# A change to a kernel

A Trainium2 kernel in Tile. Each change is traced through the code before it is run; then its result is given, and at the end why.

## The inputs

From the reference program:

~~~python
D_MODEL = 1024
BATCH = 1
SEQ = 512
DEPTH = 1
GLA_HEADS = 4
GLA_DK = D_MODEL // 8
GLA_DV = D_MODEL // 4
GLA_RANK = 16
GLA_TAU = 16.0
GLA_CHUNK = 64
SWA_HEADS = 16
SWA_KV_HEADS = 2
SWA_HEAD_DIM = 64
SWA_WINDOW = 128
ROPE_DIM = SWA_HEAD_DIM // 4
ROPE_THETA = 500000.0
D_FF = -((-8 * D_MODEL) // (3 * 256)) * 256
GLA_QK = GLA_HEADS * GLA_DK
GLA_V = GLA_HEADS * GLA_DV
SWA_Q = SWA_HEADS * SWA_HEAD_DIM
SWA_KV = SWA_KV_HEADS * SWA_HEAD_DIM
SPLIT_SIZES = (GLA_QK, GLA_QK, GLA_V, GLA_V, GLA_RANK, SWA_Q, SWA_KV, SWA_KV, D_MODEL, D_MODEL)
D_IN = sum(SPLIT_SIZES)
SPLIT_POINTS = tuple(int(s) for s in np.cumsum(SPLIT_SIZES)[:-1])
DEEPNORM_ALPHA = (2.0 * DEPTH) ** 0.25
DEEPNORM_BETA = (8.0 * DEPTH) ** -0.25
LN_EPS = 1e-5
RMS_EPS = 1e-6
kernel_name = 'hybrid_gla_swa_sink_gated_deepnorm'
_drawn_inputs = setup_inputs
def setup_inputs(seed: int = 0) -> dict:
    key = jax.random.key(seed)
    ks = jax.random.split(key, 18)
    f32 = jnp.float32
    L = DEPTH
    def nrm(k, shape, fan_in, scale=1.0):
        return jax.random.normal(k, shape, f32) * (scale * fan_in ** -0.5)
    def gain(k, shape):
        return 1.0 + 0.02 * jax.random.normal(k, shape, f32)
    def bias(k, shape, s=0.02):
        return s * jax.random.normal(k, shape, f32)
    x = jax.random.normal(ks[0], (BATCH, SEQ, D_MODEL), f32)
    offset = jax.random.randint(ks[1], (BATCH, 1), 0, 1024, dtype=jnp.int32)
    positions = offset + jnp.arange(SEQ, dtype=jnp.int32)[None, :]
    return {
        'x': x,
        'positions': positions,
        'w_in': nrm(ks[2], (L, D_MODEL, D_IN), D_MODEL),
        'w_decay_up': nrm(ks[3], (L, GLA_RANK, GLA_QK), GLA_RANK),
        'b_decay': bias(ks[4], (L, GLA_QK), 0.1),
        'gla_norm_g': gain(ks[5], (L, GLA_DV)),
        'w_branch_a': nrm(ks[6], (L, GLA_V, D_MODEL), GLA_V),
        'w_branch_b': nrm(ks[7], (L, SWA_Q, D_MODEL), SWA_Q),
        'sinks': 0.5 * jax.random.normal(ks[8], (L, SWA_HEADS), f32),
        'w_out': nrm(ks[9], (L, D_MODEL, D_MODEL), D_MODEL, DEEPNORM_BETA),
        'ln1_g': gain(ks[10], (L, D_MODEL)),
        'ln1_b': bias(ks[11], (L, D_MODEL)),
        'w_ffn_gate': nrm(ks[12], (L, D_MODEL, D_FF), D_MODEL),
        'w_ffn_up': nrm(ks[13], (L, D_MODEL, D_FF), D_MODEL),
        'w_ffn_down': nrm(ks[14], (L, D_FF, D_MODEL), D_FF, DEEPNORM_BETA),
        'ln2_g': gain(ks[15], (L, D_MODEL)),
        'ln2_b': bias(ks[16], (L, D_MODEL)),
    }
def setup_inputs(seed=0):
    import zlib
    import numpy as np
    out = dict(_drawn_inputs(seed))
    spreads = {}
    factors = {'w_decay_up': 3.239,
     'b_decay': 7.814,
     'gla_norm_g': 22.529,
     'sinks': 200.0,
     'ln1_g': 2.799,
     'ln1_b': 2.708,
     'ln2_g': 23.417,
     'ln2_b': 23.384,
     'w_branch_b': 3.981}
    for name, (base, spread) in spreads.items():
        noise = np.random.default_rng([zlib.crc32(name.encode()), seed]).standard_normal(out[name].shape)
        drawn = base * np.exp(spread * noise) if base else spread * noise
        out[name] = __import__('jax').numpy.asarray(drawn.astype(out[name].dtype))
    for name, factor in factors.items():
        out[name] = (out[name] * factor).astype(out[name].dtype)
    return out
~~~

## The kernel

This version passes the check below.

~~~python
import math
from contextlib import ExitStack, nullcontext
import concourse.bass as bass
import concourse.tile as tile
from concourse import mybir
from concourse.masks import make_identity
from concourse._compat import with_exitstack
F32 = mybir.dt.float32
F32R = mybir.dt.float32r
I32 = mybir.dt.int32
AF = mybir.ActivationFunctionType
ALU = mybir.AluOpType
AX = mybir.AxisListType
P = 128
T = 512
D = 1024
NK = D // P
NT = T // P
FF = 2816
NF = FF // P
RANK = 16
DK = 128
DV = 256
HD = 64
ALPHA = 2.0 ** 0.25
LN_EPS = 1e-5
RMS_EPS = 1e-6
TAU = 16.0
NEG = -3.0e38
C_QA, C_KA, C_VA, C_RA, C_DL = 0, 512, 1024, 2048, 3072
C_QB, C_KB, C_GA, C_GB = 3088, 4112, 4368, 5392
@with_exitstack
def tile_decoder_layer(
    ctx: ExitStack,
    tc: tile.TileContext,
    x: bass.AP,
    positions: bass.AP,
    w_in: bass.AP,
    w_decay_up: bass.AP,
    b_decay: bass.AP,
    gla_norm_g: bass.AP,
    w_branch_a: bass.AP,
    w_branch_b: bass.AP,
    sinks: bass.AP,
    w_out: bass.AP,
    ln1_g: bass.AP,
    ln1_b: bass.AP,
    w_ffn_gate: bass.AP,
    w_ffn_up: bass.AP,
    w_ffn_down: bass.AP,
    ln2_g: bass.AP,
    ln2_b: bass.AP,
    rope: bass.AP,
    out: bass.AP,
):
    nc = tc.nc
    PE, ACT, DVE, POOL = nc.tensor, nc.scalar, nc.vector, nc.gpsimd
    const = ctx.enter_context(tc.tile_pool(name="const", bufs=1))
    pool = ctx.enter_context(tc.tile_pool(name="pool", bufs=1))
    small = ctx.enter_context(tc.tile_pool(name="small", bufs=6))
    psum = ctx.enter_context(tc.tile_pool(name="psum", bufs=4, space=bass.MemoryType.PSUM))
    def big(name):
        return pool.tile([P, NK, T], F32R, tag="big", name=name, bufs=2)
    def hold(name, dt=F32):
        return pool.tile([P, 512], dt, tag="hold", name=name, bufs=44)
    def scratch(name, dt=F32):
        return pool.tile([P, 512], dt, tag="scratch", name=name, bufs=12)
    def stat(name, n):
        return small.tile([P, n], F32, tag=f"st{n}", name=name)
    def ps_mm(name):
        return psum.tile([P, 512], F32, tag="mm", name=name)
    def ps_at(name):
        return psum.tile([P, 512], F32, tag="at", name=name)
    xv, ov = x[0], out[0]
    wi = w_in[0]
    def cols(w, c0, n=256):
        v = w.rearrange("(k p) c -> p k c", p=P)
        return [v[:, k : k + 1024 // n, c0 : c0 + n] for k in range(0, NK, 1024 // n)]
    def rows(w, k0, nk, c0):
        v = w.rearrange("(k p) c -> p k c", p=P)
        return [v[:, k : k + 2, c0 : c0 + 512] for k in range(k0, k0 + nk, 2)]
    units = []
    index = {}
    def plan(key, srcs):
        index[key] = (len(units), len(srcs), srcs[0].shape[2])
        for s in srcs:
            units.append((key, s))
    plan("kv", cols(wi, C_KB))
    for j in range(2):
        plan(("qb", j), cols(wi, C_QB + 256 * j))
    plan(("va", 0), rows(wi, 0, NK, C_VA))
    for j in range(2, 4):
        plan(("qb", j), cols(wi, C_QB + 256 * j))
    plan(("va", 1), rows(wi, 0, NK, C_VA + 512))
    for j in range(2):
        plan(("ka", j), cols(wi, C_KA + 256 * j))
    for j in range(2):
        plan(("qa", j), cols(wi, C_QA + 256 * j))
    for j in range(4):
        plan(("r", j), cols(wi, C_RA + 256 * j))
    for j in range(4):
        plan(("gb", j), cols(wi, C_GB + 256 * j))
    for j in range(4):
        plan(("bb", j), cols(w_branch_b[0], 256 * j))
    for j in range(4):
        plan(("ga", j), cols(wi, C_GA + 256 * j))
    for j in range(4):
        plan(("ba", j), cols(w_branch_a[0], 256 * j))
    for j in range(2):
        plan(("wo", j), rows(w_out[0], 0, NK, 512 * j))
    for j in range(NF // 2):
        plan(("fg", j), cols(w_ffn_gate[0], 256 * j))
        plan(("fu", j), cols(w_ffn_up[0], 256 * j))
    for j in range(2):
        plan(("dn", j), rows(w_ffn_down[0], 0, NF, 512 * j))
    ahead = [3]
    NRAW = 3
    raws, ready = [], []
    def fetch_to(n):
        while len(raws) < min(n, len(units)):
            i = len(raws)
            src = units[i][1]
            raw = pool.tile([P, 1024], F32, tag="raw", name=f"raw{i}", bufs=NRAW)
            nc.sync.dma_start(raw.rearrange("p (a b) -> p a b", b=src.shape[2]), src)
            raws.append(raw)
    def prep_to(n):
        while len(ready) < min(n, len(units)):
            i = len(ready)
            fetch_to(i + 1)
            raw = raws[i]
            if units[i][0] == ("wo", 1):
                parts = [(hold(f"wh{i}_{n}", F32R), hold(f"wl{i}_{n}", F32R), raw[:, 512 * n : 512 * n + 512])
                         for n in range(2)]
            else:
                parts = [(pool.tile([P, 1024], F32R, tag="wh", name=f"wh{i}", bufs=5),
                          pool.tile([P, 1024], F32R, tag="wl", name=f"wl{i}", bufs=5), raw)]
            for wh, wl, src in parts:
                ACT.copy(wh, src)
                DVE.tensor_tensor(wl, src, wh.bitcast(F32), ALU.subtract)
            ready.append([p[0:2] for p in parts])
            fetch_to(i + NRAW)
    def weight(key, k, c0, n):
        first, cnt, width = index[key]
        per = 1024 // width
        i = first + k // per
        prep_to(i + 1 + ahead[0])
        c0 += (k % per) * width
        size = 1024 // len(ready[i])
        wh, wl = ready[i][c0 // size]
        return wh[:, c0 % size : c0 % size + n], wl[:, c0 % size : c0 % size + n]
    ident = const.tile([P, P], F32, tag="ident", name="ident")
    make_identity(nc, ident)
    wd = [hold(f"wd{i}", F32R) for i in range(2)]
    for i in range(2):
        POOL.memset(wd[i].bitcast(F32), 0.0)
    mask = const.tile([P, 2, P], F32, tag="mask", name="mask")
    POOL.memset(mask, 0.0)
    POOL.affine_select(out=mask[:, 0, :], in_=mask[:, 0, :], compare_op=ALU.is_gt, fill=NEG,
                       base=0, pattern=[[1, P]], channel_multiplier=-1)
    POOL.affine_select(out=mask[:, 1, :], in_=mask[:, 1, :], compare_op=ALU.is_ge, fill=NEG,
                       base=0, pattern=[[-1, P]], channel_multiplier=1)
    ones = hold("ones")
    POOL.memset(ones, 1.0)
    POOL.memset(ones.rearrange("p (c t) -> p c t", t=P)[:, :, 0:1], 0.0)
    eps = const.tile([P, 1], F32, tag="eps", name="eps")
    POOL.memset(eps, LN_EPS)
    bdec = const.tile([P, 4], F32, tag="bdec", name="bdec")
    gng = const.tile([P, 2], F32, tag="gng", name="gng")
    sink = const.tile([P, 16], F32, tag="sink", name="sink")
    ropec = const.tile([P, 2], F32, tag="ropec", name="ropec")
    xh, xl = big("xh"), big("xl")
    def split_evac(src, dh, dl):
        a = ACT.copy(dh, src)
        d = DVE.tensor_tensor(dl, src, dh.bitcast(F32), ALU.subtract)
        return a, d
    def transpose_in(src, t, dh, dl, tag):
        ts = slice(t * P, (t + 1) * P)
        for kg in range(2):
            pt = ps_at(f"pt_{tag}{t}_{kg}")
            for kk in range(4):
                PE.transpose(pt[:, kk * P : (kk + 1) * P], src[kg][:, kk * P : (kk + 1) * P], ident)
            ks_ = slice(4 * kg, 4 * kg + 4)
            done = split_evac(pt.rearrange("p (k t) -> p k t", t=P), dh[:, ks_, ts], dl[:, ks_, ts])
        return done
    def load_x(t):
        xr = [scratch(f"x{t}_{i}") for i in range(2)]
        for i in range(2):
            nc.sync.dma_start(xr[i], xv[t * P : (t + 1) * P, i * 512 : (i + 1) * 512])
        return xr
    def feat_tile(ps, key, m, dh, dl, n0=0, n1=T, low_last=False):
        steps = []
        for k in range(NK):
            h, l = weight(key, k, m * P, P)
            steps += [(0, k, h, dh), (0, k, h, dl), (1, k, l, dh)]
        if low_last:
            steps.sort(key=lambda s: s[0])
        for i, (_, k, w, d) in enumerate(steps):
            PE.matmul(ps[:, n0:n1], w, d[k][:, n0:n1] if isinstance(d, list) else d[:, k, n0:n1],
                      start=i == 0, stop=i == 3 * NK - 1)
    nc.scalar.preload_act_table(AF.Sin)
    xr = [load_x(0), load_x(1)]
    fetch_to(2)
    xr += [load_x(2), load_x(3)]
    wraw = scratch("wlow").rearrange("p (k c) -> p k c", k=16)
    nc.sync.dma_start(wraw[:, 0:NK, 0:16], wi[:, C_DL : C_DL + RANK].rearrange("(k p) c -> p k c", p=P))
    fetch_to(3)
    nc.sync.dma_start(ropec, rope)
    posi = scratch("posi", I32)
    nc.sync.dma_start(posi, positions.broadcast_to([P, T]))
    ur = scratch("upraw")
    for i in range(6):
        nc.gpsimd.dma_start(ur[16 * i : 16 * i + 16], w_decay_up[0])
    nc.gpsimd.dma_start(bdec, b_decay[0].rearrange("(h p) -> p h", p=P))
    nc.gpsimd.dma_start(sink, sinks.broadcast_to([P, 16]))
    nc.gpsimd.dma_start(gng, gla_norm_g[0].rearrange("(h p) -> p h", p=P))
    pk, pv, pd = ps_mm("pk"), ps_mm("pv"), ps_mm("pd")
    def low_rank_in(n0, n1):
        for k in range(NK):
            w = wd[k // 4][:, (k % 4) * P : (k % 4 + 1) * P]
            PE.matmul(pd[:, n0:n1], w, xh[:, k, n0:n1], start=k == 0, stop=False)
            PE.matmul(pd[:, n0:n1], w, xl[:, k, n0:n1], start=False, stop=k == NK - 1)
    ahead[0] = 0
    transpose_in(xr[0], 0, xh, xl, "x")
    transpose_in(xr[1], 1, xh, xl, "x")
    prep_to(2)
    feat_tile(pk, "kv", 0, xh, xl, 0, 256, low_last=True)
    feat_tile(pv, "kv", 1, xh, xl, 0, 256, low_last=True)
    for i in range(2):
        w = wd[i].rearrange("p (k c) -> p k c", k=4)
        wr = wraw[:, 4 * i : 4 * i + 4, 0:16]
        ACT.copy(w[:, :, 0:16], wr)
        DVE.tensor_tensor(w[:, :, 16:32], wr, w[:, :, 0:16].bitcast(F32), ALU.subtract)
    transpose_in(xr[2], 2, xh, xl, "x")
    act_last, dve_last = transpose_in(xr[3], 3, xh, xl, "x")
    low_rank_in(0, 256)
    feat_tile(pk, "kv", 0, xh, xl, 256, T)
    ahead[0] = 3
    with tc.issue_after(act_last.ins), tc.issue_after(dve_last.ins):
        prep_to(5)
    feat_tile(pv, "kv", 1, xh, xl, 256, T)
    low_rank_in(256, T)
    rcos, rsin = hold("rcos"), hold("rsin")
    ang, turns = scratch("ang"), scratch("turns")
    magic = 1.5 * 2.0 ** 23
    c1, c2 = 6.25, 0.03125
    c3 = math.floor((2 * math.pi - c1 - c2) * 2 ** 17) / 2 ** 17
    c4 = 2 * math.pi - c1 - c2 - c3
    PI = 3.1415925
    with tc.issue_after(dve_last.ins):
        DVE.tensor_copy(ang, posi)
        DVE.tensor_scalar(ang, ang, ropec[:, 0:1], None, ALU.mult)
        DVE.tensor_scalar(turns, ang, 1.0 / (2 * math.pi), magic, ALU.mult, ALU.add)
        DVE.tensor_scalar(turns, turns, -magic, None, ALU.add)
        for c in (c1, c2, c3, c4):
            DVE.scalar_tensor_tensor(ang, turns, -c, ang, ALU.mult, ALU.add)
        DVE.tensor_scalar(rsin, ang, PI, -PI, ALU.min, ALU.max)
        ACT.activation(rsin, rsin, AF.Sin)
        DVE.tensor_scalar(rsin, rsin, ropec[:, 1:2], None, ALU.mult)
        DVE.tensor_scalar(turns, ang, math.pi / 2, -2 * math.pi, ALU.is_gt, ALU.mult)
        DVE.scalar_tensor_tensor(rcos, ang, math.pi / 2, turns, ALU.add, ALU.add)
        DVE.tensor_scalar(rcos, rcos, PI, -PI, ALU.min, ALU.max)
        ACT.activation(rcos, rcos, AF.Sin)
    swap = [*range(8, 16), *range(0, 8), *range(16, 32)]
    def rotate(ps, name, scale):
        qs = scratch(f"{name}s")
        ACT.mul(qs, ps, scale)
        sh = scratch(f"{name}h")
        DVE.stream_shuffle(sh, qs, swap)
        POOL.tensor_tensor(qs, qs, rcos, ALU.mult)
        POOL.tensor_tensor(sh, sh, rsin, ALU.mult)
        DVE.tensor_tensor(qs, qs, sh, ALU.add)
        return qs
    LO, HI = slice(0, HD), slice(HD, P)
    kph = [hold(f"kph{i}", F32R) for i in range(2)]
    kpl = [hold(f"kpl{i}", F32R) for i in range(2)]
    vtok = hold("vtok")
    kr = rotate(pk, "kr", 1.0)
    for kv, own, oth in ((0, LO, HI), (1, HI, LO)):
        ACT.copy(kph[kv][own], kr[own])
        ACT.copy(kph[kv][oth], kr[own])
        DVE.tensor_tensor(kpl[kv][own], kr[own], kph[kv][own].bitcast(F32), ALU.subtract)
        DVE.tensor_tensor(kpl[kv][oth], kr[own], kph[kv][own].bitcast(F32), ALU.subtract)
    vf = scratch("vf")
    ACT.copy(vf, pv)
    def transpose_v():
        pvt = ps_at("pvt")
        for b in range(NT):
            PE.transpose(pvt[:, b * P : (b + 1) * P], vf[:, b * P : (b + 1) * P], ident)
        ACT.copy(vtok, pvt)
    qp = []
    def swa_query(j, m):
        pq = ps_mm(f"pq{j}_{m}")
        feat_tile(pq, ("qb", j), m, xh, xl)
        qr = rotate(pq, f"qr{j}_{m}", 0.125)
        for own, oth in ((LO, HI), (HI, LO)):
            t = hold(f"qp{len(qp)}", F32R)
            ACT.copy(t[own], qr[own])
            DVE.tensor_tensor(t[oth], qr[own], t[own].bitcast(F32), ALU.subtract)
            qp.append(t)
    obh, obl = [], []
    def swa_scores(g, b):
        kv = g // 2
        nb = 1 if b == 0 else 2
        nk = nb * P
        k0 = (b + 1 - nb) * P
        if b == 0:
            for a in range(2):
                obh.append(hold(f"obh{2 * g + a}", F32R))
                obl.append(hold(f"obl{2 * g + a}", F32R))
        mk = mask.rearrange("p a k -> p (a k)")[:, (2 - nb) * P :]
        hp = 4 // nb
        mx = stat(f"mx{g}_{b}", 4)
        sk = sink[:, 4 * g : 4 * g + 4]
        S = []
        for h0 in range(0, 4, hp):
            pt = ps_at(f"sc{g}_{b}_{h0}").rearrange("p (h k) -> p h k", h=hp)
            st = scratch(f"S{g}_{b}_{h0}").rearrange("p (h k) -> p h k", h=hp)
            for h in range(hp):
                q = qp[4 * g + h0 + h][:, b * P : (b + 1) * P]
                PE.matmul(pt[:, h, :], q, kph[kv][:, k0 : k0 + nk], start=True, stop=False)
                PE.matmul(pt[:, h, :], q, kpl[kv][:, k0 : k0 + nk], start=False, stop=True)
            for h in range(hp):
                S.append(st[:, h, :])
                DVE.tensor_tensor_reduce(st[:, h, :], pt[:, h, :], mk, 1.0, sk[:, h0 + h : h0 + h + 1],
                                         ALU.add, ALU.max, mx[:, h0 + h : h0 + h + 1])
        nm = stat(f"nm{g}_{b}", 4)
        DVE.tensor_scalar(nm, mx, -1.0, None, ALU.mult)
        es = stat(f"es{g}_{b}", 4)
        DVE.tensor_tensor(es, sk, mx, ALU.subtract)
        den = stat(f"den{g}_{b}", 4)
        for h in range(4):
            ACT.activation(S[h], S[h], AF.Exp, bias=nm[:, h : h + 1], accum_out=den[:, h : h + 1])
        ACT.activation(es, es, AF.Exp)
        DVE.tensor_tensor(den, den, es, ALU.add)
        DVE.reciprocal(den, den)
        for h in range(4):
            DVE.tensor_scalar(S[h], S[h], den[:, h : h + 1], None, ALU.mult)
        return S, nb
    def swa_values(g, b, S, nb):
        kv = g // 2
        PT = []
        for n in range(nb):
            pt = ps_at(f"pp{g}_{b}_{n}")
            for h in range(4):
                PE.transpose(pt[:, h * P : (h + 1) * P], S[h][:, n * P : (n + 1) * P], ident)
            d = scratch(f"PT{g}_{b}_{n}")
            if n == 0:
                ACT.copy(d, pt)
            else:
                DVE.tensor_copy(d, pt)
            PT.append(d.rearrange("p (h q) -> p h q", h=4))
        po = ps_at(f"po{g}_{b}").rearrange("p (a q) -> p a q", q=P)
        for n in range(nb):
            for par in range(2):
                blk = b + 1 - nb + n
                PE.matmul(po[par * HD : (par + 1) * HD, 0:2, :],
                          vtok[:, blk * P + kv * HD : blk * P + (kv + 1) * HD],
                          PT[n][:, par::2, :], start=n == 0, stop=n == nb - 1)
        bs = slice(b * P, (b + 1) * P)
        for a in range(2):
            split_evac(po[:, a, :], obh[2 * g + a][:, bs], obl[2 * g + a][:, bs])
    va = [[None] * 2 for c in range(NT)]
    def gla_values(j):
        for c in range(NT):
            va[c][j] = hold(f"va{c}_{j}")
        pa = [ps_mm(f"pva{j}_{c}") for c in range(NT)]
        for k in range(NK):
            h, l = weight(("va", j), k, 0, 512)
            for c in range(NT):
                cs = slice(c * P, (c + 1) * P)
                for i, (d, w) in enumerate(((xh, h), (xl, h), (xh, l))):
                    PE.matmul(pa[c], d[:, k, cs], w, start=k == 0 and i == 0, stop=k == NK - 1 and i == 2)
            if k == NK - 1:
                for c in range(NT):
                    ACT.copy(va[c][j], pa[c])
            if k % 2:
                yield
    def low_rank():
        ds_ = hold("dstack", F32R)
        ACT.copy(ds_[0:32], pd[0:32])
        ACT.copy(ds_[64:96], pd[0:32])
        DVE.tensor_tensor(ds_[32:64], pd[0:32], ds_[0:32].bitcast(F32), ALU.subtract)
        us = hold("upstack", F32R)
        ACT.copy(us[0:96], ur[0:96])
        DVE.tensor_tensor(us[64:96], ur[64:96], us[64:96].bitcast(F32), ALU.subtract)
        return ds_, us
    ks, qs, fdec, kt = [None] * 4, [None] * 4, [None] * 4, [None] * 4
    def decay(h, ds_, us):
        pz = ps_at(f"pz{h}")
        PE.matmul(pz, us[0:96, h * P : (h + 1) * P], ds_[0:96], start=True, stop=True)
        bd = bdec[:, h : h + 1]
        e, zm = scratch(f"e{h}"), scratch(f"zm{h}")
        ACT.activation(e, pz, AF.Abs, bias=bd)
        DVE.tensor_scalar(zm, pz, bd, 0.0, ALU.add, ALU.min)
        ACT.activation(e, e, AF.Exp, scale=-1.0)
        ACT.activation(e, e, AF.Ln, bias=1.0)
        POOL.tensor_tensor(zm, zm, e, ALU.subtract)
        DVE.tensor_tensor_scan(e, ones, zm, 0.0, ALU.mult, ALU.add)
        ev = e.rearrange("p (c t) -> p c t", t=P)
        mid, last = ev[:, :, 63:64], ev[:, :, 127:128]
        f = stat(f"f{h}", 4)
        DVE.tensor_tensor(f.unsqueeze(2), last, mid, ALU.subtract)
        DVE.tensor_tensor(f[:, 0:3].unsqueeze(2), f[:, 0:3].unsqueeze(2), mid[:, 1:4], ALU.add)
        fd = const.tile([P, 4], F32, tag=f"fd{h}", name=f"fd{h}")
        ACT.activation(fd, f, AF.Exp, scale=1.0 / TAU)
        fdec[h] = fd
        POOL.tensor_tensor(zm.rearrange("p (c t) -> p c t", t=P), ev, mid.broadcast_to([P, 4, P]), ALU.subtract)
        ks[h], qs[h] = hold(f"ks{h}"), hold(f"qs{h}")
        ACT.activation(ks[h], zm, AF.Exp, scale=-1.0 / TAU)
        ACT.activation(qs[h], zm, AF.Exp, scale=1.0 / TAU)
    def gla_key(h):
        ps = ps_mm(f"pka{h}")
        feat_tile(ps, ("ka", h // 2), h % 2, xh, xl)
        DVE.tensor_tensor(ks[h], ps, ks[h], ALU.mult)
    def gla_key_turn(h):
        pt = ps_at(f"pkt{h}")
        for c in range(NT):
            PE.transpose(pt[:, c * P : (c + 1) * P], ks[h][:, c * P : (c + 1) * P], ident)
        kt[h] = hold(f"kt{h}")
        ACT.copy(kt[h], pt)
    def gla_query(h):
        ps = ps_mm(f"pqa{h}")
        feat_tile(ps, ("qa", h // 2), h % 2, xh, xl)
        DVE.scalar_tensor_tensor(qs[h], ps, DK ** -0.5, qs[h], ALU.mult, ALU.mult)
    oah, oal = [None] * NK, [None] * NK
    rs = [None] * NK
    sc, orow = [None] * 4, [None] * 4
    ss = const.tile([P, 4, NT], F32, tag="ss", name="ss")
    def silu_r(i):
        ps = ps_mm(f"pr{i}")
        feat_tile(ps, ("r", i // 2), i % 2, xh, xl)
        rs[i] = hold(f"rs{i}")
        ACT.activation(rs[i], ps, AF.Sigmoid)
        DVE.tensor_tensor(rs[i], ps, rs[i], ALU.mult)
    def refine(y, v, w):
        DVE.reciprocal(y, y)
        if y.shape[1] == 1:
            DVE.tensor_scalar(w, v, y, y, ALU.mult, ALU.mult)
        else:
            DVE.tensor_tensor(w, y, y, ALU.mult)
            DVE.tensor_tensor(w, w, v, ALU.mult)
        DVE.tensor_scalar(w, w, -0.5, 1.5, ALU.mult, ALU.add)
        return DVE.tensor_tensor(y, y, w, ALU.mult)
    def value(h, c):
        return va[c][h // 2][:, (h % 2) * DV : (h % 2 + 1) * DV]
    St = [[None] * NT for h in range(4)]
    def gla_states(h):
        pt = ps_at(f"gs{h}")
        for c in range(NT):
            cs = slice(c * P, (c + 1) * P)
            PE.matmul(pt[:, cs], ks[h][:, cs], qs[h][:, cs], start=True, stop=True)
        sc[h] = hold(f"gsc{h}")
        ACT.copy(sc[h], pt)
        scv = sc[h].rearrange("p (c t) -> p c t", t=P)
        POOL.affine_select(out=scv, in_=scv, compare_op=ALU.is_ge, fill=0.0, base=0,
                           pattern=[[0, NT], [1, P]], channel_multiplier=-1)
        pk_ = [ps_at(f"gk{h}_{i}") for i in range(2)]
        for c in range(NT - 1):
            p = pk_[c // 2][:, (c % 2) * DV : (c % 2 + 1) * DV]
            PE.matmul(p, kt[h][:, c * P : (c + 1) * P], value(h, c), start=True, stop=True)
            S2 = pool.tile([P, DV], F32, tag="state", name=f"state{h}_{c}", bufs=6)
            f = fdec[h][:, c : c + 1]
            if c == 0:
                DVE.tensor_scalar(S2, p, f, None, ALU.mult)
            else:
                DVE.tensor_tensor(S2, p, St[h][c], ALU.add)
                DVE.tensor_scalar(S2, S2, f, None, ALU.mult)
            St[h][c + 1] = S2
    def gla_rows(h):
        orow[h] = [hold(f"or{h}_{i}") for i in range(2)]
        for i in range(2):
            po = ps_at(f"go{h}_{i}")
            for cc in range(2):
                c = 2 * i + cc
                cs = slice(c * P, (c + 1) * P)
                o = po[:, cc * DV : (cc + 1) * DV]
                PE.matmul(o, sc[h][:, cs], value(h, c), start=True, stop=c == 0)
                if c:
                    PE.matmul(o, qs[h][:, cs], St[h][c], start=False, stop=True)
            DVE.tensor_copy(orow[h][i], po)
            for cc in range(2):
                sq = pool.tile([P, DV], F32, tag="sq", name=f"sq{h}_{i}_{cc}", bufs=1)
                ACT.activation(sq, orow[h][i][:, cc * DV : (cc + 1) * DV], AF.Square,
                               accum_out=ss[:, h, 2 * i + cc : 2 * i + cc + 1])
    def gla_norm():
        v = stat("vrms", 16)
        DVE.tensor_scalar(v, ss.rearrange("p h c -> p (h c)"), 1.0 / DV, RMS_EPS, ALU.mult, ALU.add)
        y, w = stat("yrms", 16), stat("wrms", 16)
        ACT.activation(y, v, AF.Sqrt)
        refine(y, v, w)
        return y
    def gla_out(h, y):
        for c in range(NT):
            oc = orow[h][c // 2][:, (c % 2) * DV : (c % 2 + 1) * DV]
            DVE.tensor_scalar(oc, oc, y[:, 4 * h + c : 4 * h + c + 1], None, ALU.mult)
        for d in range(2):
            i = 2 * h + d
            pt = ps_at(f"pot{h}_{d}")
            for c in range(NT):
                oc = orow[h][c // 2][:, (c % 2) * DV + d * P : (c % 2) * DV + (d + 1) * P]
                PE.transpose(pt[:, c * P : (c + 1) * P], oc, ident)
            DVE.scalar_tensor_tensor(rs[i], pt, gng[:, d : d + 1], rs[i], ALU.mult, ALU.mult)
            oah[i], oal[i] = hold(f"oah{i}", F32R), hold(f"oal{i}", F32R)
            ACT.copy(oah[i], rs[i])
            POOL.tensor_tensor(oal[i], rs[i], oah[i].bitcast(F32), ALU.subtract)
    gate = []
    def gate_b(i):
        ps = ps_mm(f"pgb{i}")
        feat_tile(ps, ("gb", i // 2), i % 2, xh, xl)
        t = hold(f"gb{i}")
        ACT.activation(t, ps, AF.Sigmoid)
        gate.append(t)
    LAG = 2
    todo = [(g, b) for g in range(4) for b in range(NT)]
    pend = []
    def swa_step():
        if todo:
            u = todo.pop(0)
            pend.append((*u, *swa_scores(*u)))
        if len(pend) > LAG or (pend and not todo):
            swa_values(*pend.pop(0))
    swa_query(0, 0)
    transpose_v()
    swa_query(0, 1)
    ds_, us = low_rank()
    tc.keep_in_program_order(nc.scalar.preload_act_table_set("natural_log_exp_and_others"))
    for m in range(2):
        swa_query(1, m)
        swa_step()
    for _ in gla_values(0):
        swa_step()
    for j in (2, 3):
        for m in range(2):
            swa_query(j, m)
            swa_step()
    for _ in gla_values(1):
        swa_step()
    decay(0, ds_, us)
    for h in range(4):
        gla_key(h)
        if h < 3:
            decay(h + 1, ds_, us)
        if h:
            gla_key_turn(h - 1)
        swa_step()
    for h in range(4):
        gla_query(h)
        if h == 0:
            gla_key_turn(3)
        if todo or pend:
            swa_step()
        if h > 1:
            gla_states(h - 2)
    silu_r(0)
    gla_rows(0)
    gla_states(2)
    silu_r(1)
    gla_rows(1)
    gla_states(3)
    silu_r(2)
    gla_rows(2)
    silu_r(3)
    gla_rows(3)
    for i in range(4, 8):
        silu_r(i)
    y = gla_norm()
    for i in range(8):
        gate_b(i)
        if i % 2:
            gla_out(i // 2, y)
    for j in range(4):
        for m in range(2):
            ps = ps_mm(f"pbb{j}_{m}")
            feat_tile(ps, ("bb", j), m, obh, obl)
            DVE.tensor_tensor(gate[2 * j + m], ps, gate[2 * j + m], ALU.mult)
    gate_a = []
    for j in range(4):
        for m in range(2):
            ps = ps_mm(f"pga{j}_{m}")
            feat_tile(ps, ("ga", j), m, xh, xl)
            t = hold(f"ga{j}_{m}")
            ACT.activation(t, ps, AF.Sigmoid)
            gate_a.append(t)
    mh, ml = [], []
    for j in range(4):
        for m in range(2):
            i = 2 * j + m
            ps = ps_mm(f"pba{j}_{m}")
            feat_tile(ps, ("ba", j), m, oah, oal)
            DVE.tensor_tensor(gate_a[i], ps, gate_a[i], ALU.mult)
            DVE.tensor_tensor(gate[i], gate[i], gate_a[i], ALU.add)
            th, tl = hold(f"mh{i}", F32R), hold(f"ml{i}", F32R)
            ACT.copy(th, gate[i])
            POOL.tensor_tensor(tl, gate[i], th.bitcast(F32), ALU.subtract)
            mh.append(th)
            ml.append(tl)
    def vec_bcast(v, name):
        ts = [hold(f"{name}{i}") for i in range(2)]
        for i in range(2):
            nc.gpsimd.dma_start(ts[i], v[:, i * 512 : (i + 1) * 512].broadcast_to([P, 512]))
        return ts
    res = [[hold(f"res{t}_{i}") for i in range(2)] for t in range(NT)]
    for t in range(NT):
        for i in range(2):
            nc.gpsimd.dma_start(res[t][i], xv[t * P : (t + 1) * P, i * 512 : (i + 1) * 512])
    g1, b1 = vec_bcast(ln1_g, "g1"), vec_bcast(ln1_b, "b1")
    def norm_part(ps, t, i, stats, slot, c0=0, c1=512):
        r = res[t][i][:, c0:c1]
        DVE.scalar_tensor_tensor(r, r, ALPHA, ps[:, c0:c1], ALU.mult, ALU.add)
        DVE.bn_stats(stats[:, slot, :], r)
    def norm_end(t, stats, g, b, name, aside=(0, 0), urgent=False):
        mv = stat(f"mv{name}{t}", 2)
        DVE.bn_aggr(mv, stats)
        y, v, w = stat(f"y{name}{t}", 1), stat(f"v{name}{t}", 1), stat(f"w{name}{t}", 1)
        ACT.activation(y, mv[:, 1:2], AF.Sqrt, bias=eps)
        DVE.tensor_scalar(v, mv[:, 1:2], LN_EPS, None, ALU.add)
        def centre(i):
            r = res[t][i]
            DVE.scalar_tensor_tensor(r, r, mv[:, 0:1], g[i], ALU.subtract, ALU.mult)
        centre(0)
        if not urgent:
            centre(1)
        scaled = refine(y, v, w)
        if urgent:
            centre(1)
        for i in range(2):
            c0 = aside[i]
            if c0 < 512:
                r = res[t][i][:, c0:]
                DVE.scalar_tensor_tensor(r, r, y, b[i][:, c0:], ALU.mult, ALU.add)
            if c0:
                r = res[t][i][:, :c0]
                ACT.mul(r, r, y)
                POOL.tensor_tensor(r, r, b[i][:, :c0], ALU.add)
        return scaled
    def new_stats(name):
        return [const.tile([P, 3, 6], F32, tag=f"bn{name}{t}", name=f"bn{name}{t}") for t in range(NT)]
    st1 = new_stats("a")
    pw = [ps_mm(f"pw{t}") for t in range(NT)]
    for k in range(NK):
        h, l = weight(("wo", 0), k, 0, 512)
        for t in range(NT):
            ts = slice(t * P, (t + 1) * P)
            for i, (d, w) in enumerate(((mh, h), (ml, h), (mh, l))):
                PE.matmul(pw[t], d[k][:, ts], w, start=k == 0 and i == 0, stop=k == NK - 1 and i == 2)
    for t in range(NT):
        norm_part(pw[t], t, 0, st1[t], 0)
    wo = [weight(("wo", 1), k, 0, 512) for k in range(NK)]
    h1h, h1l = big("h1h"), big("h1l")
    for t in range(NT):
        ps = ps_mm(f"pw1_{t}")
        ts = slice(t * P, (t + 1) * P)
        n = 0
        for k in range(NK):
            for d, w in ((mh, wo[k][0]), (ml, wo[k][0]), (mh, wo[k][1])):
                PE.matmul(ps, d[k][:, ts], w, start=n == 0, stop=n == 3 * NK - 1)
                n += 1
        norm_part(ps, t, 1, st1[t], 1)
        norm_end(t, st1[t][:, 0:2, :], g1, b1, "a")
        transpose_in(res[t], t, h1h, h1l, "h")
    ah, al = [], []
    def swiglu(f, pg, pu):
        sg = scratch(f"sg{f}")
        ACT.activation(sg, pg, AF.Sigmoid)
        DVE.tensor_tensor(sg, pg, sg, ALU.mult)
        DVE.tensor_tensor(sg, pu, sg, ALU.mult)
        new = hold if f < 18 else scratch
        th, tl = new(f"ah{f}", F32R), new(f"al{f}", F32R)
        ACT.copy(th, sg)
        POOL.tensor_tensor(tl, sg, th.bitcast(F32), ALU.subtract)
        ah.append(th)
        al.append(tl)
    first = [(m, key, ps_mm(f"p{key}{m}")) for key in ("fg", "fu") for m in range(2)]
    for n0, n1 in ((0, 256), (256, T)):
        for m, key, ps in first:
            feat_tile(ps, (key, 0), m, h1h, h1l, n0, n1)
    for m in range(2):
        swiglu(m, first[m][2], first[2 + m][2])
    for f in range(2, NF):
        pg, pu = ps_mm(f"pg{f}"), ps_mm(f"pu{f}")
        feat_tile(pg, ("fg", f // 2), f % 2, h1h, h1l)
        feat_tile(pu, ("fu", f // 2), f % 2, h1h, h1l)
        swiglu(f, pg, pu)
    g2, b2 = vec_bcast(ln2_g, "g2"), vec_bcast(ln2_b, "b2")
    st2 = new_stats("b")
    def down(k, t, ps, w, start, stop, c0=0, c1=512):
        ts = slice(t * P, (t + 1) * P)
        h, l = w
        for n, (d, w) in enumerate(((ah, h), (al, h), (ah, l))):
            PE.matmul(ps[:, c0:c1], d[k][:, ts], w[:, c0:c1], start=start and n == 0, stop=stop and n == 2)
    pw = [ps_mm(f"pdn0_{t}") for t in range(NT)]
    for k in range(NF):
        w = weight(("dn", 0), k, 0, 512)
        for t in range(NT):
            down(k, t, pw[t], w, k == 0, k == NF - 1)
    for t in range(NT):
        norm_part(pw[t], t, 0, st2[t], 0)
    spans = [[(0, 512)]] * (NT - 1) + [[(0, 256), (256, 512)]]
    pw = [[(ps_mm if len(c) == 1 else ps_at)(f"pdn1_{t}_{i}") for i in range(len(c))] for t, c in enumerate(spans)]
    split = NF - 8
    for k in range(split):
        w = weight(("dn", 1), k, 0, 512)
        for t in range(NT):
            for ps, span in zip(pw[t], spans[t]):
                down(k, t, ps, w, k == 0, False, *span)
    last = [weight(("dn", 1), k, 0, 512) for k in range(split, NF)]
    aside = [(0, 0), (0, 0), (512, 512), (256, 0)]
    scaled = None
    for t in range(NT):
        for n, (ps, span) in enumerate(zip(pw[t], spans[t])):
            for k in range(split, NF):
                down(k, t, ps, last[k - split], False, k == NF - 1, *span)
            with tc.issue_after(scaled.ins) if n else nullcontext():
                norm_part(ps, t, 1, st2[t], 1 + n, *span)
        scaled = norm_end(t, st2[t][:, 0 : 1 + len(spans[t]), :], g2, b2, "b", aside[t], t == NT - 1)
        nc.sync.dma_start(ov[t * P : (t + 1) * P, 0:512], res[t][0])
        nc.scalar.dma_start(ov[t * P : (t + 1) * P, 512:D], res[t][1])
_INS = ["x", "positions", "w_in", "w_decay_up", "b_decay", "gla_norm_g", "w_branch_a", "w_branch_b",
        "sinks", "w_out", "ln1_g", "ln1_b", "w_ffn_gate", "w_ffn_up", "w_ffn_down", "ln2_g", "ln2_b"]
def rope_constants():
    import numpy as np
    c = np.zeros((P, 2), np.float32)
    for p in range(P):
        d = p % HD
        if d < 16:
            c[p, 0] = np.float32(500000.0 ** (-(d % 8) / 8.0))
            c[p, 1] = -1.0 if d < 8 else 1.0
    return c
def kernel(**inputs):
    import numpy as np
    import concourse.bacc as bacc
    from concourse.bass_utils import run_bass_kernel_spmd
    nc = bacc.Bacc("TRN2", target_bir_lowering=False, num_devices=1)
    arrays, args = {}, []
    feed = [(n, np.ascontiguousarray(inputs[n])) for n in _INS] + [("rope", rope_constants())]
    for name, a in feed:
        arrays[f"in_{name}_dram"] = a
        args.append(nc.dram_tensor(f"in_{name}_dram", a.shape, mybir.dt.from_np(a.dtype), kind="ExternalInput").ap())
    args.append(nc.dram_tensor("out_0_dram", (1, T, D), F32, kind="ExternalOutput").ap())
    with tile.TileContext(nc, schedule_with_timeline_sim=True) as tc:
        tile_decoder_layer(tc, *args)
    r = run_bass_kernel_spmd(nc, [arrays], core_ids=[0])
    return r.results[0]["out_0_dram"]
~~~

## The check

Each version is built for the chip and then run in the instruction-level simulator with its race detector on. The run must end, and the outputs must be finite and agree with the reference within bounds. A version can fail by a data race, a semaphore race, a deadlock, NaN or inf, wrong values, a read of memory that it has not written, or a refusal by the build. The simulator fills memory that was never written with NaN and refuses most reads of bytes that still belong to an earlier tile. Tile gives a tile its slot at its first write; tiles of one tag take their slots in the order in which the code first writes them, while other ready work may be reordered; a deadlock over slots is found when the kernel is built. The race detector takes semaphore waits and drains, with what follows from them, as order. Queue order serves between TensorE's matmuls and transposes, except in the row-tile case below; on another engine it does not order a compute instruction's write after an earlier compute instruction's read, whatever the distance. It also counts as data races, when nothing orders them, two engines on one PSUM bank and 32-partition quadrant, reads included; two matmuls from different row tiles of one tiling mode into one bank and quadrant; and two Pool instructions in which different Q7 cores both read or both write the same 16 partitions, the cores being counted from each operand's start partition. A wait on an engine's compute instruction covers its earlier compute instructions. Most reads of SBUF or PSUM bytes last written under another tensor's name are refused, padding included.

## Change 1, to the kernel above

~~~diff
--- before.py
+++ after.py
@@ -412,12 +412,6 @@
         ps = ps_mm(f"pka{h}")
         feat_tile(ps, ("ka", h // 2), h % 2, xh, xl)
         DVE.tensor_tensor(ks[h], ps, ks[h], ALU.mult)
-    def gla_key_turn(h):
-        pt = ps_at(f"pkt{h}")
-        for c in range(NT):
-            PE.transpose(pt[:, c * P : (c + 1) * P], ks[h][:, c * P : (c + 1) * P], ident)
-        kt[h] = hold(f"kt{h}")
-        ACT.copy(kt[h], pt)
     def gla_query(h):
         ps = ps_mm(f"pqa{h}")
         feat_tile(ps, ("qa", h // 2), h % 2, xh, xl)
@@ -441,45 +435,70 @@
             DVE.tensor_tensor(w, w, v, ALU.mult)
         DVE.tensor_scalar(w, w, -0.5, 1.5, ALU.mult, ALU.add)
         return DVE.tensor_tensor(y, y, w, ALU.mult)
+    St = [[None] * NT for h in range(4)]
+    vs = [None] * 4
+    def pair(name):
+        return scratch(f"{name}h", F32R), scratch(f"{name}l", F32R)
+    def split(src, name):
+        h, l = pair(name)
+        split_evac(src, h, l)
+        return h, l
+    def product(out_, lhs, rhs, start, stop):
+        for n, (i, j) in enumerate(((0, 0), (1, 0), (0, 1))):
+            PE.matmul(out_, lhs[i], rhs[j], start=start and n == 0, stop=stop and n == 2)
+    def part(hl, c, n):
+        return [t[:, c * n : (c + 1) * n] for t in hl]
     def value(h, c):
-        return va[c][h // 2][:, (h % 2) * DV : (h % 2 + 1) * DV]
-    St = [[None] * NT for h in range(4)]
+        return part(vs[h][c // 2], c % 2, DV)
     def gla_states(h):
         pt = ps_at(f"gs{h}")
         for c in range(NT):
             cs = slice(c * P, (c + 1) * P)
             PE.matmul(pt[:, cs], ks[h][:, cs], qs[h][:, cs], start=True, stop=True)
-        sc[h] = hold(f"gsc{h}")
-        ACT.copy(sc[h], pt)
-        scv = sc[h].rearrange("p (c t) -> p c t", t=P)
-        POOL.affine_select(out=scv, in_=scv, compare_op=ALU.is_ge, fill=0.0, base=0,
+        raw_ = hold(f"gsc{h}")
+        ACT.copy(raw_, pt)
+        rv = raw_.rearrange("p (c t) -> p c t", t=P)
+        POOL.affine_select(out=rv, in_=rv, compare_op=ALU.is_ge, fill=0.0, base=0,
                            pattern=[[0, NT], [1, P]], channel_multiplier=-1)
+        pk_ = ps_at(f"pkt{h}")
+        for c in range(NT):
+            PE.transpose(pk_[:, c * P : (c + 1) * P], ks[h][:, c * P : (c + 1) * P], ident)
+        kt[h] = split(pk_, f"kt{h}")
+        vs[h] = [pair(f"v{h}_{i}") for i in range(2)]
+        for c in range(NT):
+            src = va[c][h // 2][:, (h % 2) * DV : (h % 2 + 1) * DV]
+            vh, vl = value(h, c)
+            ACT.copy(vh, src)
+            POOL.tensor_tensor(vl, src, vh.bitcast(F32), ALU.subtract)
         pk_ = [ps_at(f"gk{h}_{i}") for i in range(2)]
         for c in range(NT - 1):
             p = pk_[c // 2][:, (c % 2) * DV : (c % 2 + 1) * DV]
-            PE.matmul(p, kt[h][:, c * P : (c + 1) * P], value(h, c), start=True, stop=True)
-            S2 = pool.tile([P, DV], F32, tag="state", name=f"state{h}_{c}", bufs=6)
+            product(p, part(kt[h], c, P), value(h, c), True, True)
+            S2 = pool.tile([P, DV], F32, tag="state", name=f"state{h}_{c}", bufs=2)
             f = fdec[h][:, c : c + 1]
             if c == 0:
                 DVE.tensor_scalar(S2, p, f, None, ALU.mult)
             else:
-                DVE.tensor_tensor(S2, p, St[h][c], ALU.add)
+                DVE.tensor_tensor(S2, p, last, ALU.add)
                 DVE.tensor_scalar(S2, S2, f, None, ALU.mult)
-            St[h][c + 1] = S2
+            last = S2
+            St[h][c + 1] = [pool.tile([P, DV], F32R, tag="state2", name=f"state{h}_{c}_{i}", bufs=6) for i in range(2)]
+            split_evac(S2, *St[h][c + 1])
+        qs[h] = split(qs[h], f"qs{h}")
+        sc[h] = split(raw_, f"sc{h}")
     def gla_rows(h):
         orow[h] = [hold(f"or{h}_{i}") for i in range(2)]
         for i in range(2):
             po = ps_at(f"go{h}_{i}")
             for cc in range(2):
                 c = 2 * i + cc
-                cs = slice(c * P, (c + 1) * P)
                 o = po[:, cc * DV : (cc + 1) * DV]
-                PE.matmul(o, sc[h][:, cs], value(h, c), start=True, stop=c == 0)
+                product(o, part(sc[h], c, P), value(h, c), True, c == 0)
                 if c:
-                    PE.matmul(o, qs[h][:, cs], St[h][c], start=False, stop=True)
+                    product(o, part(qs[h], c, P), St[h][c], False, True)
             DVE.tensor_copy(orow[h][i], po)
             for cc in range(2):
-                sq = pool.tile([P, DV], F32, tag="sq", name=f"sq{h}_{i}_{cc}", bufs=1)
+                sq = pool.tile([P, DV], F32, tag="state", name=f"sq{h}_{i}_{cc}", bufs=2)
                 ACT.activation(sq, orow[h][i][:, cc * DV : (cc + 1) * DV], AF.Square,
                                accum_out=ss[:, h, 2 * i + cc : 2 * i + cc + 1])
     def gla_norm():
@@ -540,13 +559,9 @@
         gla_key(h)
         if h < 3:
             decay(h + 1, ds_, us)
-        if h:
-            gla_key_turn(h - 1)
         swa_step()
     for h in range(4):
         gla_query(h)
-        if h == 0:
-            gla_key_turn(3)
         if todo or pend:
             swa_step()
         if h > 1:
~~~

### Trace

1. The hunks, in order.
- Hunk 1 removes `gla_key_turn` (a PSUM "at" tile, hold tile `kt`).
- Hunk 2 adds `pair`, `split`, `product`, `part`. `kt`, `vs`, `qs` and `sc` become hi/lo F32R pairs under tag "scratch" (`bufs=12`). The key transpose moves into `gla_states`. Tag "state" drops from 6 to 2 slots, new tag "state2" has 6, `sq` moves to "state". `gla_rows` uses three-matmul products.
- Hunk 3 removes the calls to `gla_key_turn`. The order of `gla_states` and `gla_rows` calls is unchanged.

2. Call order after the change. In the query loop, `if h > 1: gla_states(h - 2)` runs `gla_states(0)` at h=2 and `gla_states(1)` at h=3. Then come `silu_r(0)`, `gla_rows(0)`, `gla_states(2)`, `silu_r(1)`, `gla_rows(1)`. So two `gla_states` calls are written before the first `gla_rows`.

3. Attention steps still pending at that point. `todo` holds 16 units. Calls of `swa_step`: 2 with `swa_query(1, m)`, 4 with `gla_values(0)` (yields at k=1,3,5,7), 4 with j=2,3, 4 with `gla_values(1)`, 4 in the key loop: 18 calls. With `LAG = 2`, `pend` holds 2 after each of calls 2 to 15. Call 16 empties `todo` and pops one, calls 17 and 18 pop the last two. In the query loop `todo or pend` is false, so no S or PT scratch tile competes. All 12 scratch slots can be free when `gla_states(0)` starts, once `decay(3)` has released `e3` and `zm3`.

4. Scratch tiles first written by one `gla_states(h)`, in code order:
- `kt[h] = split(pk_, ...)`: kth, ktl (2 tiles).
- `vs[h] = [pair(...) for i in range(2)]`: written at c=0 (v_0 h, l) and c=2 (v_1 h, l), 4 tiles.
- `qs[h] = split(qs[h], ...)`: 2 tiles.
- `sc[h] = split(raw_, ...)`: 2 tiles.
Ten tiles per head.

5. Last reader of each. Once split, `kt` is read only by `product(p, part(kt[h], c, P), value(h, c), True, True)`, c=0..2, inside `gla_states`. The v pairs are read there and again by `product(o, part(sc[h], c, P), value(h, c), True, c == 0)` in `gla_rows(h)`. Once split, the `qs` and `sc` pairs are read only in `gla_rows(h)`. After `gla_states(0)`, 8 tiles stay live until `gla_rows(0)` has run; 4 slots are free once kt0 is released.

6. Does `gla_states(1)` fit? kt1 takes 2 of the 4 free slots, v1_0 takes the other 2: 12 in use. At c=2, `ACT.copy(vh, src)` needs a slot for v1_1h. kt1 is freed only after the c=2 product, which reads `value(1, 2)`, that is v1_1h and v1_1l. So the only slots that can free are head 0's eight, released by `gla_rows(0)`. In program order the demand before `gla_rows(0)` peaks at 8 + 8 = 16 against 12.

7. Can the scheduler pull `gla_rows(0)` ahead? It writes no scratch tile, so the scratch order alone does not forbid it. Its first instructions write `po = ps_at("go0_0")`, tag "at", 4 slots. Tiles of one tag are first written in code order, and `gla_states(1)` writes gs1, pkt1, gk1_0, gk1_1 before go0_0 appears.
- gk1_0 is first written at c=0, from kt1 and v1_0: possible.
- gk1_1 is `pk_[c // 2]` at c=2; its first write is the matmul with `rhs[0]` = `value(1, 2)` hi = `part(vs[1][1], 0, DV)`, which is v1_1h.
- go0_0 must follow gk1_1.
The chain: go0_0 after gk1_1, gk1_1 after the write of v1_1h, v1_1h after a scratch release, and every release left needs a `gla_rows(0)` product into go0_0 or go0_1. That is a closed cycle.

8. Recount of the 12 holders, looking for one that frees without `gla_rows(0)`. v0_0h, v0_0l, v0_1h, v0_1l, qs0h, qs0l, sc0h, sc0l: all read in `gla_rows(0)`. kt1h, kt1l: read at c=2; both of them, since `product` uses `lhs[0]` and `lhs[1]`, against v1_1h. v1_0h, v1_0l: read in `gla_rows(1)`. Since scratch tiles are first written in code order, all twelve precede v1_1h. None can be released, on any schedule.

9. Tag "state2", 6 slots. Each head writes 3 × 2 = 6 tiles, read in `gla_rows(h)` through `St[h][c]`, c=1..3. Head 0 fills all six. Head 1's `split_evac(S2, *St[1][1])` waits for `gla_rows(0)`. Does that close a second cycle? gk1_1's first write does not depend on it; "at" slots: gs1 and pkt1 free after their copies, so go0_0 could get a bank. But `sq` is now tag "state" with 2 slots: state1_0, state1_1, state1_2 precede sq0_0_0. state1_0 is released after its split, which needs a state2 slot. `St[0][1]` frees after the c=1 products into go0_0, `St[0][2]` and `St[0][3]` after go0_1's products, and none of these matmuls needs `sq`. This would resolve by reordering, were step 7 absent.

10. Tag "state" within one head. c=0 writes slot A; c=1 writes slot B reading `last` = A; c=2 needs A, free after c=1's add and A's split. Two slots suffice for the chain. `last` is assigned at c=0 before its first read at c=1.

11. Operands. `product` takes F32R on both sides, 128 × 128 stationary, 256 moving columns into half a bank. `PE.transpose` reads `ks[h]` in F32, written by `gla_key`. The score matmul reads `qs[h]` before it is rebound. `POOL.tensor_tensor(vl, src, vh...)` has only SBUF operands, all from partition 0. kt columns 384..511 are written and no product reads them.

12. PSUM flags. In gk_0, c=0's group stops before c=1's `start=True`, and matmuls run in program order, so the cleared bits hit a finished sum; the Trainium skill, PSUM — Partial Sum Buffer, states that this flag clears bits and leaves data. In `go`, cc=0's products all precede cc=1's start. The sums are intact.

13. Space. "state" goes from 6 KiB to 2 KiB per partition, "sq" (1 KiB) goes, "state2" adds 6 KiB: net +1 KiB. The printed tags: big 32, hold 88, scratch 24, raw 12, wh 20, wl 20, state 2, state2 6 give 204 KiB = 208,896 bytes. Const adds ident 512, mask 1,024 and about 18 small tiles; small adds 4 tags × 6 slots. Their padding is not fixed by the printed lines; at 128 bytes each that is near 5,400 bytes, total about 215,800 against roughly 208 KiB = 212,992, and at 32 bytes each about 212,500. A refusal for space is possible but cannot be settled.

14. Weighing. The scratch/"at" cycle of steps 6 to 8 follows from the printed counts and holds on every schedule; a deadlock over slots is found at build. The space total of step 13 is tight, but grows by only 1 KiB and is uncertain. No race or wrong value would be reached. The forecast is a deadlock at `gla_states(1)`, on the write of v1_1h.

Verdict before the run: it deadlocks (chance of passing: 5 in 100).

### Result

The version deadlocked.

~~~text
DeadlockException: Deadlock detected!
Tile v1_1h_2315 (needed by I-2321, InstTensorCopy from kernel.py::471) is waiting for a slot of tag 'scratch' of pool 'pool' (bufs=12); all of that tag's slots are held by kt1h_2309, kt1l_2310, qs0h_2262, qs0l_2263, sc0h_2266, sc0l_2267, v0_0h_2219, v0_0l_2220, v0_1h_2221, v0_1l_2222, v1_0h_2313, v1_0l_2314.
Tile state1_0_0_2332 (needed by I-2334, InstTensorCopy from kernel.py::173) is waiting for a slot of tag 'state2' of pool 'pool' (bufs=6); all of that tag's slots are held by state0_0_0_2238, state0_0_1_2239, state0_1_0_2248, state0_1_1_2249, state0_2_0_2258, state0_2_1_2259.
Tile wh35_2845 (needed by I-2847, InstTensorCopy from kernel.py::138) is waiting for a slot of tag 'wh' of pool 'pool' (bufs=5); all of that tag's slots are held by wh30_2371, wh31_2639, wh32_2645, wh33_2777, wh34_2783.
Tile raw38_2855 (needed by I-2856, InstDMACopy from kernel.py::124) is waiting for a slot of tag 'raw' of pool 'pool' (bufs=3); all of that tag's slots are held by raw35_2781, raw36_2787, raw37_2849.
Tile pr5_2816 (needed by I-2817, InstMatmult from kernel.py::198) is waiting for a slot of tag 'mm' of pool 'psum' (bufs=4); all of that tag's slots are held by pr1_2507, pr2_2638, pr3_2713, pr4_2776.
If the tiles on a line above must be live at the same time, raise bufs= for their tag or give some of them another tag.
  line 755, in kernel: with tile.TileContext(nc, schedule_with_timeline_sim=True) as tc:
~~~

## Trying a fix

Step 6, closed by steps 7 and 8, names this fault: v1_1h finds twelve "scratch" slots held, eight by head 0, kt1h, kt1l, v1_0h and v1_0l by head 1. Each gla_rows(h) must be written before gla_states(h + 1); that also frees the six "state2" slots.

~~~diff
--- before.py
+++ after.py
@@ -565,14 +565,15 @@
         if todo or pend:
             swa_step()
-        if h > 1:
-            gla_states(h - 2)
+        if h > 2:
+            gla_states(h - 3)
     silu_r(0)
     gla_rows(0)
-    gla_states(2)
+    gla_states(1)
     silu_r(1)
     gla_rows(1)
-    gla_states(3)
+    gla_states(2)
     silu_r(2)
     gla_rows(2)
+    gla_states(3)
     silu_r(3)
     gla_rows(3)
~~~

In code order one head now needs at most 10 of 12 "scratch", 6 of 6 "state2", 2 of 2 "state" and 4 of 4 "at" slots before its rows release them. Tag "hold" stays near 34 of 44 there. The bytes are unchanged, so the tight space total of step 13 remains the main risk: with small tiles padded to 32 bytes it comes to about 212,500 against about 208 KiB. The split products should keep the values. Chance of passing: 87 in 100.

The patched version passed the check.

The pass confirms that this call order breaks the slot cycle and that the bytes fit; it was not run on a chip. The patch cures the fault for the check. It gives up writing the next head's states ahead of `gla_rows(h)`. "Each gla_rows(h) must be written before gla_states(h + 1)" is too strong: v pairs from `hold` would also open the "scratch" cycle, though that was not run.

## Why change 1 failed

The deciding rule comes from the check's description: tiles of one tag are first written in code order. Under tag "at" it keeps `gla_rows(0)`, the reader that would release slots, behind an instruction that needs the missing one. The message does not print that link; it follows from the code. Before the change the same call order was safe because these operands were 'hold' tiles (`bufs=44`).

On a chip. The build stops while the instructions are being ordered, so no program exists and nothing reaches a chip.

The trace in hindsight. Steps 6 to 8 decided it, and they hold: step 7 supplied the "at" link. Step 9's 'state2' wait appears in the message too; its claim that reordering alone would resolve that wait was not run, and the patched version avoids it by writing `gla_rows(h)` before the next head's states. Step 13 rested on guessed padding; the patched version keeps the same tags and `bufs` and passed, so space was no fault. Steps 10 to 12 concern lines that the patched version keeps, and the simulator accepted them.

To carry over. When a change moves long-lived operands to a tag with few slots, count that tag's live tiles at each point of the call order up to their last reader. If the count exceeds `bufs`, check whether the releasing reader must wait, through its operands or by tag order for its own output tile, for an instruction that needs the missing slot.
